# Rework of the w_in projection schedule: partial sums reloaded into PSUM, two stick-breaking gate chunks folded into the early visits, first adaLN sums and late vector loads rearranged

A Trainium2 kernel in Tile, reviewed for correctness before it was run.

## The reference

~~~python
import math
import jax, jax.numpy as jnp
from jax import lax
import numpy as np
D_MODEL = 2048
BATCH = 1
SEQ = 256
DEPTH = 1
MIX_W = D_MODEL // 2
M_HEADS = 4
M_DH = MIX_W // M_HEADS
M_CONV = 4
M_CHUNK = 128
DA_HEADS = 8
DA_DH = MIX_W // (2 * DA_HEADS)
SB_HEADS = 8
SB_DH = MIX_W // SB_HEADS
Q_BLOCK = 128
N_BRANCH = 3
D_FF = ((8 * D_MODEL // 3 + 255) // 256) * 256
FF_CONV = 3
N_MOD = 6
EPS = 1e-6
IN_SIZES = (MIX_W, MIX_W, MIX_W, MIX_W, M_HEADS, M_HEADS,
            MIX_W, MIX_W, MIX_W,
            MIX_W, MIX_W, MIX_W,
            D_MODEL, D_MODEL, D_MODEL)
N_IN = sum(IN_SIZES)
kernel_name = "hybrid_mlstm_diffattn_stickbreak_convffn"
def rmsnorm(x, g):
    xf = x.astype(jnp.float32)
    y = xf * lax.rsqrt(jnp.mean(xf * xf, axis=-1, keepdims=True) + EPS)
    return (y * g.astype(jnp.float32)).astype(x.dtype)
def causal_dwconv(x, w):
    k = w.shape[0]
    return lax.conv_general_dilated(
        x, w[:, None, :].astype(x.dtype), window_strides=(1,), padding=[(k - 1, 0)],
        dimension_numbers=('NWC', 'WIO', 'NWC'), feature_group_count=x.shape[-1])
def split_cols(z, sizes):
    outs, off = [], 0
    for s in sizes:
        outs.append(z[..., off:off + s])
        off += s
    return outs
def to_blocks(t, axis, blk):
    shp = t.shape
    t = t.reshape(shp[:axis] + (shp[axis] // blk, blk) + shp[axis + 1:])
    return jnp.moveaxis(t, axis, 0)
def mlstm_chunkwise(q, k, v, i_pre, f_pre):
    b_, h_, s_, d = q.shape
    q = q * (d ** -0.5)
    logf = jax.nn.log_sigmoid(f_pre)
    xs = (to_blocks(q, 2, M_CHUNK), to_blocks(k, 2, M_CHUNK), to_blocks(v, 2, M_CHUNK),
          to_blocks(i_pre, 2, M_CHUNK), to_blocks(logf, 2, M_CHUNK))
    causal = jnp.tril(jnp.ones((M_CHUNK, M_CHUNK), dtype=bool))
    def step(carry, inp):
        C, n, m = carry
        qc, kc, vc, ic, fc = inp
        b = jnp.cumsum(fc, axis=-1)
        dmat = jnp.where(causal, b[..., :, None] - b[..., None, :] + ic[..., None, :], -jnp.inf)
        m_inter = b + m[..., None]
        m_t = jnp.maximum(jnp.max(dmat, axis=-1), m_inter)
        w = jnp.einsum('bhtd,bhsd->bhts', qc, kc) * jnp.exp(dmat - m_t[..., None])
        decay = jnp.exp(m_inter - m_t)
        num = jnp.einsum('bhts,bhsd->bhtd', w, vc) + decay[..., None] * jnp.einsum('bhtd,bhde->bhte', qc, C)
        den = jnp.sum(w, axis=-1) + decay * jnp.einsum('bhtd,bhd->bht', qc, n)
        h = num / jnp.maximum(jnp.abs(den), jnp.exp(-m_t))[..., None]
        b_last = b[..., -1]
        g = b_last[..., None] - b + ic
        m_new = jnp.maximum(b_last + m, jnp.max(g, axis=-1))
        wk = jnp.exp(g - m_new[..., None])
        carry_decay = jnp.exp(b_last + m - m_new)
        C = carry_decay[..., None, None] * C + jnp.einsum('bhs,bhsd,bhse->bhde', wk, kc, vc)
        n = carry_decay[..., None] * n + jnp.einsum('bhs,bhsd->bhd', wk, kc)
        return (C, n, m_new), h
    init = (jnp.zeros((b_, h_, d, d), jnp.float32), jnp.zeros((b_, h_, d), jnp.float32),
            jnp.zeros((b_, h_), jnp.float32))
    _, hs = lax.scan(step, init, xs)
    return jnp.moveaxis(hs, 0, 2).reshape(b_, h_, s_, d)
def differential_attention(q, k, v, lam):
    b_, h_, _, s_, dh = q.shape
    qb = to_blocks(q, 3, Q_BLOCK)
    key_pos = jnp.arange(s_)
    def block(args):
        qi, idx = args
        q_pos = idx * Q_BLOCK + jnp.arange(Q_BLOCK)
        s = jnp.einsum('bhcqd,bhckd->bhcqk', qi, k).astype(jnp.float32)
        s = jnp.where(key_pos[None, :] <= q_pos[:, None], s, -jnp.inf)
        p = jax.nn.softmax(s, axis=-1)
        a = p[:, :, 0] - lam * p[:, :, 1]
        return jnp.einsum('bhqk,bhkd->bhqd', a.astype(v.dtype), v)
    out = lax.map(block, (qb, jnp.arange(s_ // Q_BLOCK)))
    return jnp.moveaxis(out, 0, 2).reshape(b_, h_, s_, v.shape[-1])
def stick_breaking_attention(q, k, v):
    b_, h_, s_, d = q.shape
    scale = d ** -0.5
    qb = to_blocks(q, 2, Q_BLOCK)
    key_pos = jnp.arange(s_)
    def block(args):
        qi, idx = args
        q_pos = idx * Q_BLOCK + jnp.arange(Q_BLOCK)
        z = jnp.einsum('bhqd,bhkd->bhqk', qi, k).astype(jnp.float32) * scale
        mask = key_pos[None, :] < q_pos[:, None]
        log_1m = jnp.where(mask, jax.nn.log_sigmoid(-z), 0.0)
        suffix = lax.cumsum(log_1m, axis=3, reverse=True) - log_1m
        a = jnp.where(mask, jnp.exp(jax.nn.log_sigmoid(z) + suffix), 0.0)
        return jnp.einsum('bhqk,bhkd->bhqd', a.astype(v.dtype), v)
    out = lax.map(block, (qb, jnp.arange(s_ // Q_BLOCK)))
    return jnp.moveaxis(out, 0, 2).reshape(b_, h_, s_, d)
def setup_inputs(seed: int = 0) -> dict:
    key = jax.random.key(seed)
    ks = jax.random.split(key, 24)
    nrm = jax.random.normal
    L, D = DEPTH, D_MODEL
    return {
        "x": nrm(ks[0], (BATCH, SEQ, D), jnp.float32),
        "c": nrm(ks[1], (BATCH, D), jnp.float32),
        "w_ada": nrm(ks[2], (L, D, N_MOD * D), jnp.float32) * (0.5 * D ** -0.5),
        "b_ada": nrm(ks[3], (L, N_MOD * D), jnp.float32) * 0.02,
        "g_mix": 1.0 + 0.02 * nrm(ks[4], (L, D), jnp.float32),
        "g_ffn": 1.0 + 0.02 * nrm(ks[5], (L, D), jnp.float32),
        "w_in": nrm(ks[6], (L, D, N_IN), jnp.float32) * D ** -0.5,
        "b_gate_if": jnp.concatenate([0.1 * nrm(ks[7], (L, M_HEADS), jnp.float32),
                                      3.0 + 0.5 * nrm(ks[8], (L, M_HEADS), jnp.float32)], axis=-1),
        "w_mconv": nrm(ks[9], (L, M_CONV, 2 * MIX_W), jnp.float32) * M_CONV ** -0.5,
        "g_mout": 1.0 + 0.02 * nrm(ks[10], (L, M_HEADS, M_DH), jnp.float32),
        "g_dq": 1.0 + 0.02 * nrm(ks[11], (L, DA_DH), jnp.float32),
        "g_dk": 1.0 + 0.02 * nrm(ks[12], (L, DA_DH), jnp.float32),
        "lam_q1": 0.1 * nrm(ks[13], (L, DA_DH), jnp.float32),
        "lam_k1": 0.1 * nrm(ks[14], (L, DA_DH), jnp.float32),
        "lam_q2": 0.1 * nrm(ks[15], (L, DA_DH), jnp.float32),
        "lam_k2": 0.1 * nrm(ks[16], (L, DA_DH), jnp.float32),
        "g_dsub": 1.0 + 0.02 * nrm(ks[17], (L, 2 * DA_DH), jnp.float32),
        "w_branch": nrm(ks[18], (L, N_BRANCH, MIX_W, D), jnp.float32) * MIX_W ** -0.5,
        "w_out": nrm(ks[19], (L, D, D), jnp.float32) * D ** -0.5,
        "w_up": nrm(ks[20], (L, D, 2 * D_FF), jnp.float32) * D ** -0.5,
        "w_ffconv": nrm(ks[21], (L, FF_CONV, D_FF), jnp.float32) * FF_CONV ** -0.5,
        "w_down": nrm(ks[22], (L, D_FF, D), jnp.float32) * D_FF ** -0.5,
    }
def reference(x, c, w_ada, b_ada, g_mix, g_ffn, w_in, b_gate_if, w_mconv, g_mout, g_dq, g_dk,
              lam_q1, lam_k1, lam_q2, lam_k2, g_dsub, w_branch, w_out, w_up, w_ffconv, w_down):
    B, S, D = x.shape
    for l in range(DEPTH):
        mod = (jax.nn.silu(c) @ w_ada[l] + b_ada[l]).reshape(B, N_MOD, 1, D)
        sh1, sc1, gt1, sh2, sc2, gt2 = (mod[:, j] for j in range(N_MOD))
        h = rmsnorm(x, g_mix[l]) * (1.0 + sc1) + sh1
        z = h @ w_in[l]
        (mq, mk, mv, mo, mi, mf, dq, dk, dv, sq, sk, sv,
         gm, gd, gs) = split_cols(z, IN_SIZES)
        mqk = jax.nn.silu(causal_dwconv(jnp.concatenate([mq, mk], axis=-1), w_mconv[l]))
        mq, mk = mqk[..., :MIX_W], mqk[..., MIX_W:]
        heads_m = lambda t: t.reshape(B, S, M_HEADS, M_DH).transpose(0, 2, 1, 3).astype(jnp.float32)
        i_pre = (mi + b_gate_if[l, :M_HEADS]).transpose(0, 2, 1).astype(jnp.float32)
        f_pre = (mf + b_gate_if[l, M_HEADS:]).transpose(0, 2, 1).astype(jnp.float32)
        hm = mlstm_chunkwise(heads_m(mq), heads_m(mk), heads_m(mv), i_pre, f_pre)
        hm = rmsnorm(hm.transpose(0, 2, 1, 3), g_mout[l]).astype(x.dtype)
        out_m = hm.reshape(B, S, MIX_W) * jax.nn.sigmoid(mo)
        lam_init = 0.8 - 0.6 * math.exp(-0.3 * l)
        lam = (jnp.exp(jnp.sum(lam_q1[l] * lam_k1[l])) - jnp.exp(jnp.sum(lam_q2[l] * lam_k2[l]))
               + lam_init).astype(jnp.float32)
        qd = rmsnorm(dq.reshape(B, S, DA_HEADS, 2, DA_DH), g_dq[l]) * (DA_DH ** -0.5)
        kd = rmsnorm(dk.reshape(B, S, DA_HEADS, 2, DA_DH), g_dk[l])
        vd = dv.reshape(B, S, DA_HEADS, 2 * DA_DH).transpose(0, 2, 1, 3)
        od = differential_attention(qd.transpose(0, 2, 3, 1, 4), kd.transpose(0, 2, 3, 1, 4), vd, lam)
        od = rmsnorm(od.transpose(0, 2, 1, 3), g_dsub[l]) * (1.0 - lam_init)
        out_d = od.reshape(B, S, MIX_W)
        heads_s = lambda t: t.reshape(B, S, SB_HEADS, SB_DH).transpose(0, 2, 1, 3)
        osb = stick_breaking_attention(heads_s(sq), heads_s(sk), heads_s(sv))
        out_s = osb.transpose(0, 2, 1, 3).reshape(B, S, MIX_W)
        merged = (jax.nn.sigmoid(gm) * (out_m @ w_branch[l, 0])
                  + jax.nn.sigmoid(gd) * (out_d @ w_branch[l, 1])
                  + jax.nn.sigmoid(gs) * (out_s @ w_branch[l, 2]))
        x = x + gt1 * (merged @ w_out[l])
        h = rmsnorm(x, g_ffn[l]) * (1.0 + sc2) + sh2
        hid = h @ w_up[l]
        gate = causal_dwconv(hid[..., :D_FF], w_ffconv[l])
        x = x + gt2 * ((jax.nn.silu(gate) * hid[..., D_FF:]) @ w_down[l])
    return x
_drawn_inputs = setup_inputs
def setup_inputs(seed=0):
    import zlib
    import numpy as np
    out = dict(_drawn_inputs(seed))
    spreads = {}
    factors = {'g_mix': 8.0,
     'g_ffn': 8.0,
     'g_mout': 8.0,
     'g_dq': 8.0,
     'g_dk': 8.0,
     'lam_q1': 8.0,
     'lam_k1': 8.0,
     'lam_q2': 8.0,
     'lam_k2': 8.0,
     'g_dsub': 8.0}
    for name, (base, spread) in spreads.items():
        noise = np.random.default_rng([zlib.crc32(name.encode()), seed]).standard_normal(out[name].shape)
        drawn = base * np.exp(spread * noise) if base else spread * noise
        out[name] = __import__('jax').numpy.asarray(drawn.astype(out[name].dtype))
    for name, factor in factors.items():
        out[name] = (out[name] * factor).astype(out[name].dtype)
    return out
~~~

## The kernel before

This version passed the check below.

Parts that the change does not touch are left out, as marked.

~~~python
import math
from collections import deque
from contextlib import ExitStack, nullcontext
import concourse.bass as bass
import concourse.tile as tile
from concourse import mybir
from concourse.masks import make_identity
from concourse._compat import with_exitstack
F32 = mybir.dt.float32
F32R = mybir.dt.float32r
AF = mybir.ActivationFunctionType
ALU = mybir.AluOpType
AX = mybir.AxisListType
PSUM = bass.MemoryType.PSUM
P = 128
S = 256
NT = S // P
D = 2048
KD = D // P
MW = 1024
KM = MW // P
DFF = 5632
MH = 4
MDH = 256
HEADS = 8
EPS = 1e-6
LAM_INIT = 0.8 - 0.6 * math.exp(-0.3 * 0)
BIG = 3.0e38
C_MQ, C_MK, C_MV, C_MO = 0, 1024, 2048, 3072
C_IF = 4096
C_SQ, C_SK, C_SV = 7176, 8200, 9224
C_GM, C_GD, C_GS = 10248, 12296, 14344
# ... lines 33 to 39 left out
):
# ... lines 41 to 44 left out
    const = ctx.enter_context(tc.tile_pool(name="const", bufs=1))
    slots = ctx.enter_context(tc.tile_pool(name="slots", bufs=1))
    rawp = ctx.enter_context(tc.tile_pool(name="rawp", bufs=3))
    adap = ctx.enter_context(tc.tile_pool(name="adap", bufs=3))
    hip = ctx.enter_context(tc.tile_pool(name="hip", bufs=4))
    lop = ctx.enter_context(tc.tile_pool(name="lop", bufs=4))
    tmp = ctx.enter_context(tc.tile_pool(name="tmp", bufs=2))
    gp = ctx.enter_context(tc.tile_pool(name="gp", bufs=3, space=PSUM))
    mx = ctx.enter_context(tc.tile_pool(name="mx", bufs=4, space=PSUM))
    adaps = ctx.enter_context(tc.tile_pool(name="adaps", bufs=1, space=PSUM))
    def slot(i, name):
        n = NT * MH * (MDH + 1) + 8 if i == 2 else 2048
        return slots.tile([P, n], F32, tag=f"s{i}", name=name)
    def bank(name):
        return mx.tile([P, 512], F32, tag="mx", name=name)
    def wide(name):
        return tmp.tile([P, 512], F32, tag="wide", name=name, bufs=3)
    def sidewide(name):
        return tmp.tile([P, 512], F32, tag="sidewide", name=name, bufs=4)
    def small(name):
        return tmp.tile([P, 256], F32, tag="small", name=name, bufs=3)
    V, A, T = nc.vector, nc.scalar, nc.tensor
    ident = const.tile([P, P], F32, name="ident")
    make_identity(nc, ident)
    ones = const.tile([P, P], F32, name="ones")
    nc.gpsimd.memset(ones, 1.0)
    ones_r = const.tile([P, P], F32R, name="ones_r")
    A.copy(ones_r, ones)
    def masked(name, base, fill, chan, step, cmp):
        m = const.tile([P, P], F32, name=name)
# ... lines 75 to 79 left out
    tri = const.tile([P, P], F32R, name="tri")
    A.copy(tri, tri_f)
    mstrict = masked("mstrict", 1.0, 0.0, -1, 1, ALU.is_gt)
    mcausal = masked("mcausal", 1.0, 0.0, -1, 1, ALU.is_ge)
    mdiff = masked("mdiff", BIG, -BIG, 1, -1, ALU.is_ge)
    eps_c = const.tile([P, 1], F32, name="eps_c")
    nc.gpsimd.memset(eps_c, EPS)
    rows = slot(2, "rows")
    crow, csig, rowsA = rows[0:KD, 0:P], rows[0:KD, P:2 * P], rows[0:80, 2 * P:3 * P]
    nc.sync.dma_start(crow, c[0].rearrange("(k p) -> k p", p=P))
    A.activation(csig, crow, AF.Sigmoid)
    b_rows = b_ada[0].rearrange("(k p) -> k p", p=P)
    nc.scalar.dma_start(rowsA[0:16], g_mix[0].rearrange("(k p) -> k p", p=P))
# ... lines 93 to 95 left out
    root = const.tile([P, 1], F32, name="root")
    A.activation(root, eps_c, AF.Sqrt)
    pc, pg = bank("pc"), bank("pg")
    T.transpose(pc[:, 0:KD], csig, ident[:KD, :KD])
    ccol = const.tile([P, KD], F32, name="ccol")
    V.tensor_copy(ccol, pc[:, 0:KD])
    pe = T.transpose(pg[:, 0:80], rowsA, ident[:80, :80])
    colsA = const.tile([P, 80], F32, name="colsA")
# ... lines 104 to 106 left out
    for b_c in (bsc1_c, bsc2_c):
        V.tensor_scalar(b_c, b_c, 1.0, None, ALU.add)
    NF = DFF // P
    cols = const.tile([P, 223], F32, name="cols")
    gffn_c, gmout_c = cols[:, 0:16], cols[:, 16:24]
    gsub_c, gdq_c, gdk_c = cols[:, 24:25], cols[:, 25:26], cols[:, 26:27]
    mconv_c = cols[:, 27:91]
    ffconv_c = cols[:, 91:223]
    bif = const.tile([MH, 2], F32, name="bif")
    nlam = const.tile([P, 1], F32, name="nlam")
    def late_vectors():
        rows = slot(3, "rows2")
        rowsB, rowsC = rows[0:27, 0:P], rows[0:64, P:2 * P]
        rowsD = rows[0:NF, 2 * P:5 * P].rearrange("k (j p) -> k j p", j=3)
        def ld(*args):
            with tc.issue_after(state["load"].ins):
                nc.gpsimd.dma_start(*args)
        ld(rowsB[0:16], g_ffn[0].rearrange("(k p) -> k p", p=P))
        ld(rowsB[16:24], g_mout[0].rearrange("h (k p) -> (h k) p", p=P))
        ld(rowsB[24:25], g_dsub)
        for r in range(2):
            ld(rowsB[25:26, r * 64:(r + 1) * 64], g_dq)
            ld(rowsB[26:27, r * 64:(r + 1) * 64], g_dk)
        ld(rowsC, w_mconv[0].rearrange("j (k p) -> (j k) p", p=P))
        ld(rowsD, w_ffconv[0].rearrange("j (k p) -> k j p", p=P))
        ld(bif, b_gate_if.rearrange("o (g h) -> h (o g)", h=MH))
        lamv = rows[0:1, 640:896].rearrange("o (v d) -> o v d", v=4)
        for i, lv in enumerate((lam_q1, lam_k1, lam_q2, lam_k2)):
            ld(lamv[:, i, :], lv)
        yield
        pv = adaps.tile([P, 512], F32, tag="adaps", name="pv")
        T.transpose(pv[:, 0:27], rowsB, ident[:27, :27])
        T.transpose(pv[:, 27:91], rowsC, ident[:64, :64])
        for j in range(3):
            T.transpose(pv[:, 91 + NF * j:91 + NF * (j + 1)], rowsD[:, j, :], ident[:NF, :NF])
        A.copy(cols, pv[:, 0:223])
        yield
        V.tensor_scalar(gsub_c, gsub_c, 1.0 - LAM_INIT, None, ALU.mult)
        V.tensor_scalar(gdq_c, gdq_c, 64.0 ** -0.5, None, ALU.mult)
        lp = rows[0:1, 896:1024].rearrange("o (v d) -> o v d", v=2)
        V.tensor_tensor(lp, lamv[:, 0::2, :], lamv[:, 1::2, :], ALU.mult)
        ls = const.tile([1, 2], F32, name="ls")
        V.tensor_reduce(ls, lp, AX.X, ALU.add)
        A.activation(ls, ls, AF.Exp)
        nl = const.tile([1, 1], F32, name="nl")
        V.scalar_tensor_tensor(nl, ls[:, 1:2], -LAM_INIT, ls[:, 0:1], ALU.add, ALU.subtract)
        yield
        plam = adaps.tile([P, 512], F32, tag="adaps", name="plam")
        T.matmul(plam[:, 0:1], lhsT=ones[0:1, :], rhs=nl, start=True, stop=True)
        V.tensor_copy(nlam, plam[:, 0:1])
    def spin(n, pb=None):
        if pb is None:
            pb = gp.tile([P, 512], F32, tag="gp", name="spin")
        for _ in range(n):
            m = T.matmul(pb.rearrange("p (a b) -> p a b", a=4), lhsT=ones_r,
                         rhs=ones_r.unsqueeze(1).broadcast_to([P, 4, P]), start=True, stop=True)
        return m
    side = deque()
    ada = deque()
    state = {"ada": 0.0, "side": 0.0, "split": None, "load": None, "hold": None, "h": 0, "started": False}
    def pump(queue, n):
        done = 0
        while queue and done < n:
            try:
                next(queue[0])
                done += 1
            except StopIteration:
                queue.popleft()
    def drain(queue):
        pump(queue, 1 << 30)
    rates = {"ada": 0.0, "side": 1.0}
    def tick():
        for key, queue in (("ada", ada), ("side", side)):
            state[key] += rates[key]
            n = int(state[key])
            state[key] -= n
            pump(queue, n)
    def ada_mac(accs, raw, kt0, nk):
        for k in range(nk):
            kt = kt0 + k
            acc = accs[kt % len(accs)]
            if kt < len(accs):
                V.tensor_scalar(acc, raw[:, k, :], ccol[:, kt:kt + 1], None, ALU.mult)
            else:
                state["mac"] = V.scalar_tensor_tensor(acc, raw[:, k, :], ccol[:, kt:kt + 1], acc, ALU.mult, ALU.add)
    def partition_sums(acc):
        pm = adaps.tile([P, 512], F32, tag="adaps", name="pm")
        for k in range(4):
            T.transpose(pm[:, k * P:(k + 1) * P], acc[:, k * P:(k + 1) * P], ident)
        sums = tmp.tile([P, 4], F32, tag="sums", name="sums")
        V.tensor_reduce(sums, pm.rearrange("p (k f) -> p k f", k=4), AX.X, ALU.add)
        return sums
    def ada_sums(accs, k0, nk):
        pm = adaps.tile([P, 512], F32, tag="adaps", name="pm")
        for i, acc in enumerate(accs):
            for k in range(2 * nk):
                m = T.matmul(pm[:, k:k + 1], lhsT=acc[:, k * P:(k + 1) * P], rhs=ones[:, 0:1],
                             start=k + i == 0, stop=i == len(accs) - 1, skip_group_check=True)
        if k0 == 0:
            with tc.issue_after(m.ins):
                spin(4)
        ks = slice(k0, k0 + nk)
        V.tensor_tensor(b1[:, ks], pm[:, 0:nk], bsh1_c[:, ks], ALU.add)
        V.tensor_tensor(a1[:, ks], pm[:, nk:2 * nk], bsc1_c[:, ks], ALU.add)
        V.tensor_tensor(a1[:, ks], a1[:, ks], gmix_c[:, ks], ALU.mult)
        make_h(k0, k0 + nk)
    def ada_first(k0):
        accs = [adap.tile([P, 512], F32, tag="acc", name="acc", bufs=2)]
        if k0 == 0:
            accs.append(sidewide("acc2"))
        for q in range(4):
            raw = rawp.tile([P, 4, 512], F32, tag="raw", name="raw")
            step = 2 if k0 == 0 and q == 3 else 4
            for j in range(0, 4, step):
                for i in range(2):
                    r0, c0 = q * 512 + j * P, i * D + k0 * P
                    with tc.issue_after(state["load"].ins) if k0 else nullcontext():
                        load = nc.sync.dma_start(raw[:, j:j + step, i * 256:(i + 1) * 256],
                                                 w_ada[r0:r0 + step * P, c0:c0 + 256].rearrange("(k p) f -> p k f", p=P))
            if k0 == 0:
                state["load"] = load
            with tc.issue_after(state["first"].ins) if k0 == 2 and q == 0 else nullcontext():
                ada_mac(accs, raw, 4 * q, 4)
            yield
        ada_sums(accs, k0, 2)
    def ada_quad(k0, acc):
        for q in range(8):
            raw = rawp.tile([P, 2, 1024], F32, tag="raw", name="raw4")
            for i in range(2):
                r0, c0 = q * 256, i * D + k0 * P
                with tc.issue_after(state["load"].ins):
                    nc.sync.dma_start(raw[:, :, i * 512:(i + 1) * 512],
                                      w_ada[r0:r0 + 256, c0:c0 + 512].rearrange("(k p) f -> p k f", p=P))
            for k in range(2):
                ada_mac([acc], raw[:, k:k + 1, :], 2 * q + k, 1)
                yield
        ada_sums([acc], k0, 4)
    def ada_late(comp, g):
        acc = adap.tile([P, 512], F32, tag="acc", name="acc", bufs=2)
        c0 = comp * D + g * 512
        for q in range(8):
            raw = adap.tile([P, 2, 512], F32, tag="ada", name="araw")
            with tc.issue_after(state["load"].ins):
                nc.sync.dma_start(raw, w_ada[q * 256:(q + 1) * 256, c0:c0 + 512].rearrange("(k p) f -> p k f", p=P))
            with tc.issue_after(state["split"].ins):
                ada_mac([acc], raw, 2 * q, 2)
            yield acc
    def ada_columns(comp, bcol, dst, gcol=None):
        for g in range(4):
            for acc in ada_late(comp, g):
                yield
            pm = partition_sums(acc)
            ks = slice(4 * g, 4 * g + 4)
            V.tensor_tensor(dst[:, ks], pm[:, 0:4], bcol[:, ks], ALU.add)
            if gcol is not None:
                V.tensor_tensor(dst[:, ks], dst[:, ks], gcol[:, ks], ALU.mult)
    def ada_row(comp, dst):
        for g in range(4):
            for acc in ada_late(comp, g):
                yield
            br = adap.tile([P, 2, 512], F32, tag="ada", name="br")[:, 0, :]
# ... lines 268 to 270 left out
            pr = adaps.tile([P, 512], F32, tag="adaps", name="pr")
            parts = adap.tile([P, 2, 512], F32R, tag="ada", name="parts")
            split(parts[:, 0, :], parts[:, 1, :], acc)
            for i in range(2):
                T.matmul(pr, lhsT=ones_r, rhs=parts[:, i, :], start=i == 0, stop=i == 1)
            A.copy(dst[:, g * 512:(g + 1) * 512], pr)
    a1 = const.tile([P, KD], F32, name="a1")
    b1 = const.tile([P, KD], F32, name="b1")
    a2 = const.tile([P, KD], F32, name="a2")
    b2 = const.tile([P, KD], F32, name="b2")
    def weights(rows, nk, n, hold=None):
        if nk == 2:
            raw = adap.tile([P, 2, 512], F32, tag="ada", name="raw2")
        else:
            raw = rawp.tile([P, 4, 512], F32, tag="raw", name="raw")
        with tc.issue_after(state["load"].ins) if not state["started"] else nullcontext():
            state["started"] = True
            state["load"] = nc.sync.dma_start(raw[:, :nk, :n], rows.rearrange("(k p) f -> p k f", p=P))
        his, los = [], []
        for k0 in range(0, nk, 2):
            hi = hip.tile([P, 2, 512], F32R, tag="hi", name="hi")
            lo = lop.tile([P, 2, 512], F32R, tag="lo", name="lo")
            A.copy(hi[:, :, :n], raw[:, k0:k0 + 2, :n])
            with tc.issue_after(hold.ins) if hold else nullcontext():
                state["split"] = V.tensor_tensor(lo[:, :, :n], raw[:, k0:k0 + 2, :n], hi[:, :, :n].bitcast(F32),
                                                 ALU.subtract)
            his.append(hi)
            los.append(lo)
        return his, los
    def gemm(orient, act, W, row0, col0, n, kt0, kt1, hold=None, hold_all=False, acc=None):
        started = set() if acc is None or kt0 == 0 else {0, 1}
        if orient == "H":
            acc = [p.tile([P, 512], F32, tag=g, name="acch") for p, g in ((gp, "gp"), (mx, "mx"), (mx, "mx"), (gp, "gp"))]
        elif acc is None:
            acc = [gp.tile([P, 512], F32, tag="gp", name="gp") for _ in range(2)]
        ah, al = act if orient != "H" else (act, None)
        nt = 2 if orient == "T" else n // P
        per = 2 if orient == "F" else 1
        flip = orient == "H" and (kt1 - kt0) % 8 == 0
        def mms(t, ks, s0, wh, wl, part=None):
            if orient == "T":
                o, sl = acc[t][:, :n], slice(t * P, (t + 1) * P)
            elif orient == "H":
                sl = slice(t * P, (t + 1) * P)
                both = (wh, 2 * S), (wl, S)
                for w, m in (both[::-1] if flip else both) if part is None else both[part:part + 1]:
                    for k in ks:
                        start = t not in started
                        started.add(t)
                        T.matmul(acc[t][:, 0:m], lhsT=w[k // 2][:, k % 2, sl], rhs=ah(s0 + k)[:, 0:m], start=start,
                                 stop=s0 + k == kt1 - 1 and w is (wh if flip else wl), skip_group_check=True)
                return
            else:
                o, sl = acc[t // 2][:, (t % 2) * S:(t % 2 + 1) * S], slice(t * P, (t + 1) * P)
            for w, acts in ((wh, (ah, al)), (wl, (ah,))):
                for k in ks:
                    wk = w[k // 2][:, k % 2, :]
                    for a in acts:
                        b = t // per
                        start = b not in started
                        started.add(b)
                        kw = dict(start=start, stop=s0 + k == kt1 - 1 and w is wl, skip_group_check=True)
                        if orient == "T":
                            T.matmul(o, lhsT=a(s0 + k)[:, sl], rhs=wk[:, :n], **kw)
                        else:
                            T.matmul(o, lhsT=wk[:, sl], rhs=a(s0 + k), **kw)
        for s0 in range(kt0, kt1, 4):
            nk = min(4, kt1 - s0)
            r0 = row0 + s0 * P
            wh, wl = weights(W[r0:r0 + nk * P, col0:col0 + n], nk, n, hold if s0 > kt0 or hold_all else None)
            last = s0 + nk >= kt1
            if orient == "H" and not last:
                odd = (s0 - kt0) // 4 % 2
                for part in (odd, 1 - odd):
                    for t in range(nt):
                        mms(t, range(nk), s0, wh, wl, part)
            else:
                for ks in ([range(nk)] if last else [range(k0, k0 + 2) for k0 in range(0, nk, 2)]):
                    for t in range(nt):
                        mms(t, ks, s0, wh, wl)
            if not last:
                tick()
        return acc
    def split(hi, lo, src):
        A.copy(hi, src)
        return V.tensor_tensor(lo, src, hi.bitcast(F32), ALU.subtract)
    h1 = [slots.tile([P, KD // 2, 2 * S], F32R, tag=t, name="h1") for t in ("hh", "hl")]
    h1act = lambda kt: h1[kt // 8][:, kt % 8, :]
    hact = (lambda kt: h1act(kt)[:, 0:S], lambda kt: h1act(kt)[:, S:2 * S])
    xnT = [slot(8, "xnT0"), slot(9, "xnT1")]
    xnT_k = lambda kt: xnT[kt // 8][:, (kt % 8) * S:(kt % 8 + 1) * S]
    def load_x():
        xt = []
        for tt in range(NT):
            t = slot(3 + tt, f"x{tt}")
            nc.sync.dma_start(t, x2d[tt * P:(tt + 1) * P, :])
            xt.append(t)
        return xt
    def norm_x(xt):
        ss = const.tile([P, NT], F32, name="ss1")
        sqd = slot(0, "sqd")
        for tt in range(NT):
            A.activation(sqd, xt[tt], AF.Square, accum_out=ss[:, tt:tt + 1])
        A.activation(ss, ss, AF.Sqrt, scale=1.0 / D, bias=eps_c)
        V.reciprocal(ss, ss)
        for tt in range(NT):
            A.activation(xt[tt], xt[tt], AF.Copy, scale=ss[:, tt:tt + 1])
        with tc.issue_after(pe.ins):
            m = spin(14)
        for k2 in range(KD // 2):
            pb = bank("pxt")
            for j in range(2):
                for tt in range(NT):
                    k = 2 * k2 + j
                    with tc.issue_after(m.ins):
                        last = T.transpose(pb[:, j * S + tt * P:j * S + (tt + 1) * P], xt[tt][:, k * P:(k + 1) * P], ident)
            with tc.issue_after(last.ins):
                m = spin(2 if k2 < KD // 2 - 1 else 5)
            A.copy(xnT[k2 // 4][:, (k2 % 4) * 512:(k2 % 4 + 1) * 512], pb)
    def make_h(kt0, kt1):
        ts = []
        for kt in range(kt0, kt1):
            t = small("ht")
            ts.append(t)
            hi, lo = hact[0](kt), hact[1](kt)
            if kt0 == 0:
                A.activation(hi, xnT_k(kt), AF.Identity, scale=a1[:, kt:kt + 1], bias=b1[:, kt:kt + 1])
                V.tensor_scalar(t, xnT_k(kt), a1[:, kt:kt + 1], b1[:, kt:kt + 1], ALU.mult, ALU.add)
                state["split"] = V.tensor_tensor(lo, t, hi.bitcast(F32), ALU.subtract)
            else:
                A.activation(t, xnT_k(kt), AF.Identity, scale=a1[:, kt:kt + 1], bias=b1[:, kt:kt + 1])
                state["split"] = split(hi, lo, t)
        if kt0 == 0:
            state["first"] = state["split"]
        state["h"] = kt1
    xt = load_x()
    h0 = ada_first(0)
    next(h0)
    norm_x(xt)
    for _ in h0:
        state["mac0"] = state["mac"]
    sqT, skT, sv = slot(0, "sqT"), slot(1, "skT"), slot(2, "sv")[:, 0:2048]
    dq, dk, dv = slot(5, "dq"), slot(6, "dk"), slot(7, "dv")
    zif = const.tile([P, NT, 8], F32, name="zif")
    def dest_F(t, ch):
        return lambda b: [(slice(0, 512), t[:, ch * 1024 + b * 512:ch * 1024 + (b + 1) * 512])]
    def dest_T(t, ch):
        return lambda b: [(slice(0, 512), t[:, b * MW + ch * 512:b * MW + (ch + 1) * 512])]
    def dest_D(i):
        def f(b):
            pieces = []
            for lo_, hi_, t in ((0, 8, None), (8, 1032, dq), (1032, 2056, dk), (2056, 3080, dv)):
                s_, e_ = max(lo_, i * 440), min(hi_, (i + 1) * 440)
                if s_ >= e_:
                    continue
                if t is None:
                    d = zif[:, b, s_:e_]
                else:
                    d = t[:, b * MW + s_ - lo_:b * MW + e_ - lo_]
                pieces.append((slice(s_ - i * 440, e_ - i * 440), d))
            return pieces
        return f
    first = []
    for ch in range(2):
        first.append(("F", C_SQ + ch * 512, 512, dest_F(sqT, ch), 128.0 ** -0.5))
    for ch in range(2):
        first.append(("F", C_SK + ch * 512, 512, dest_F(skT, ch), 1.0))
    for ch in range(2):
        first.append(("T", C_SV + ch * 512, 512, dest_T(sv, ch), 1.0))
    for i in range(7):
        first.append(("T", C_IF + 440 * i, 440, dest_D(i), 1.0))
    def shaped(src, dst):
        return src.rearrange("p (a b) -> p a b", a=dst.shape[1]) if len(dst.shape) == 3 else src
    def partial(ci, kt0, kt1):
        orient, col0, n, dest, scale = first[ci]
        while state["h"] < kt1:
            pump(ada, 1)
        if kt0 == 0 and ci == 0:
            state["first"], done = state["mac0"], state["first"]
        pin = kt0 == 0 and ci < 2
        if kt0 == 0 and ci < 2:
            kept[ci] = [bank("kept"), bank("kept")]
        acc = gemm(orient, hact, w_in, 0, col0, n, kt0, kt1, hold=state["first"] if pin else None, hold_all=pin,
                   acc=kept.get(ci))
        if kt0 == 0 and ci == 0:
            state["first"] = done
        for b in range(2):
            for cs, d in dest(b):
                if ci in kept:
                    if kt1 == KD:
                        A.activation(d, shaped(acc[b][:, cs], d), AF.Copy, scale=scale)
                elif kt0 == 0:
                    A.activation(d, shaped(acc[b][:, cs], d), AF.Copy, scale=scale)
                else:
                    V.scalar_tensor_tensor(d, shaped(acc[b][:, cs], d), scale, d, ALU.mult, ALU.add)
        tick()
    kept = {}
    quads = slot(4, "quads")
    ada.append(ada_first(2))
    ada.extend(ada_quad(k0, quads[:, (i % 2) * 1024:(i % 2 + 1) * 1024]) for i, k0 in enumerate((4, 8, 12)))
    done = [0] * 13
    def visit(cis, kt1, rate):
        rates["ada"] = rate
        for ci in cis:
            partial(ci, done[ci], kt1)
            done[ci] = kt1
    visit(range(0, 9), 2, 0.72)
    visit(range(9, 13), 4, 2.1)
    visit(range(0, 9), 4, 1.1)
    side.append(late_vectors())
    rates["side"] = 0.4
    visit(range(0, 10), 8, 1.72)
    visit(range(10, 13), 12, 1.36)
    visit(range(0, 7), 12, 1.36)
    drain(ada)
    drain(side)
    def stick():
        oh = slots.tile([P, KM, S], F32R, tag="s3", name="osh")
        ol = slots.tile([P, KM, S], F32R, tag="s4", name="osl")
        stick.out = (lambda kt: oh[:, kt, :], lambda kt: ol[:, kt, :])
        ez = slot(9, "ez")
        z, e, spB = ez[:, 0:768], ez[:, 768:1536], ez[:, 1536:1792]
        pairs = lambda t: t.rearrange("p (j s) -> p j s", j=2)
        m2 = mstrict.unsqueeze(1).broadcast_to([P, 2, P])
        for h in range(0, HEADS, 2):
            pzA, pzB = bank("pzA"), bank("pzB")
            for j in range(2):
                hs = (h + j) * S
                T.matmul(pzA[:, j * S:(j + 1) * S], lhsT=skT[:, hs:hs + P], rhs=sqT[:, hs:hs + S],
                         start=True, stop=True)
                T.matmul(pzB[:, j * P:(j + 1) * P], lhsT=skT[:, hs + P:hs + S], rhs=sqT[:, hs + P:hs + S],
                         start=True, stop=True)
            V.tensor_copy(z[:, 0:512], pzA)
            V.tensor_copy(z[:, 512:768], pzB[:, 0:256])
            A.activation(e, z, AF.Abs)
            yield
            A.activation(e, e, AF.Exp, scale=-1.0)
            A.activation(e, e, AF.Ln, bias=1.0)
            yield
            spA = sidewide("spA")
            V.scalar_tensor_tensor(spA, z[:, 0:512], 0.0, e[:, 0:512], ALU.max, ALU.add)
            V.scalar_tensor_tensor(spB, z[:, 512:768], 0.0, e[:, 512:768], ALU.max, ALU.add)
# ... lines 513 to 515 left out
            hiA, loA, hlB = (tmp.tile([P, 512], F32R, tag="sidewide", name=n, bufs=4) for n in ("hiA", "loA", "hlB"))
# ... lines 517 to 521 left out
            puA, puB = bank("puA"), bank("puB")
            T.matmul(puA, lhsT=tri, rhs=hiA, start=True, stop=False, skip_group_check=True)
            T.matmul(puA, lhsT=tri, rhs=loA, start=False, stop=False, skip_group_check=True)
            T.matmul(puB[:, 0:256], lhsT=tri, rhs=hiB, start=True, stop=False)
            T.matmul(puB[:, 0:256], lhsT=tri, rhs=loB, start=False, stop=True)
            T.matmul(pairs(puA)[:, :, P:S], lhsT=ones_r, rhs=pairs(hiB), start=False, stop=False, skip_group_check=True)
            T.matmul(pairs(puA)[:, :, P:S], lhsT=ones_r, rhs=pairs(loB), start=False, stop=True, skip_group_check=True)
            V.tensor_tensor(z[:, 0:512], z[:, 0:512], puA, ALU.subtract)
            V.tensor_tensor(z[:, 512:768], z[:, 512:768], puB[:, 0:256], ALU.subtract)
# ... lines 531 to 545 left out
    def diff():
        sq = slot(2, "dsq")[:, 0:2048]
        rs = const.tile([P, 2, NT, 16], F32, name="rs")
# ... lines 549 to 574 left out
        for h in range(HEADS):
            hs = h * S
            sc, nm = [], tmp.tile([P, 2, 2], F32, tag="nm", name="nm")
            sm = tmp.tile([P, 2, 2], F32, tag="sm", name="sm")
# ... lines 579 to 618 left out
        oh = slots.tile([P, KM, S], F32R, tag="s6", name="odh")
        ol = slots.tile([P, KM, S], F32R, tag="s7", name="odl")
        diff.out = (lambda kt: oh[:, kt, :], lambda kt: ol[:, kt, :])
        sq2 = slot(0, "dsq2")
        ro = const.tile([P, NT * HEADS], F32, name="ro")
# ... lines 624 to 651 left out
    def mlstm(mqT, mkT, sig):
# ... lines 653 to 676 left out
        M = gr[0:MH, 5 * S:6 * S]
# ... lines 678 to 685 left out
        a_c = const.tile([P, NT, MH], F32, name="a_c")
        em_c = const.tile([P, NT, MH], F32, name="em_c")
# ... lines 688 to 692 left out
        den = const.tile([P, NT, MH], F32, name="den")
        ssq = const.tile([P, NT, MH], F32, name="ssq")
# ... lines 695 to 729 left out
        V.tensor_tensor(ssq, ssq, den, ALU.mult)
        A.activation(ssq, ssq, AF.Sqrt, scale=1.0 / MDH, bias=eps_c)
        V.reciprocal(ssq, ssq)
        V.tensor_tensor(ssq, ssq, den, ALU.mult)
# ... lines 734 to 740 left out
        oh = slots.tile([P, KM, S], F32R, tag="s1", name="omh")
        ol = slots.tile([P, KM, S], F32R, tag="s5", name="oml")
        mlstm.out = (lambda kt: oh[:, kt, :], lambda kt: ol[:, kt, :])
        yield from to_features(num, oh, ol, lambda h: gmout_c[:, h:h + 1])
    mg = []
    def gates(col_g, ch, dst):
        acc = gemm("T", hact, w_in, 0, col_g + ch * 512, 512, 0, KD)
        for tt in range(NT):
            A.activation(dst[tt], acc[tt], AF.Sigmoid)
        tick()
    def mg_of(ch):
        o = (ch % 2) * 512
        return [mg[ch // 2][:, tt * 1024 + o:tt * 1024 + o + 512] for tt in range(NT)]
    def branch(bi, col_g, act, order):
        for ch in range(4):
            if order == 0:
                sg = mg_of(ch)
            else:
                sg = [wide("sg"), wide("sg")]
                gates(col_g, ch, sg)
            accb = gemm("T", act, w_branch[bi], 0, ch * 512, 512, 0, KM)
            for tt in range(NT):
                d = mg_of(ch)[tt]
                V.tensor_tensor(sg[tt], accb[tt], sg[tt], ALU.mult)
                if order:
                    V.tensor_tensor(d, d, sg[tt], ALU.add)
            if order == 2:
                for k2 in range(2):
                    pb = bank("pmg")
                    for tt in range(NT):
                        for j in range(2):
                            k = 2 * k2 + j
                            T.transpose(pb[:, j * S + tt * P:j * S + (tt + 1) * P], mg_of(ch)[tt][:, k * P:(k + 1) * P],
                                        ident)
                    h0 = (ch % 2) * 4 + 2 * k2
                    split(mgh[ch // 2][:, h0:h0 + 2, :], mgl[ch // 2][:, h0:h0 + 2, :],
                          pb.rearrange("p (a t) -> p a t", a=2))
            tick()
    rates["ada"] = 0.0
    def ada_rest():
        yield from ada_columns(3, bsh2_c, b2)
        yield from ada_columns(4, bsc2_c, a2, gffn_c)
    ada.append(ada_rest())
    rates["side"] = 2.4
    for ci in range(13):
        partial(ci, done[ci], 16)
        if ci == 5:
            side.append(stick())
    rates["side"] = 2.0
    rates["ada"] = 0.9
    mg.append(slot(8, "mg0"))
    for ch in range(2):
        gates(C_GS, ch, mg_of(ch))
    drain(side)
    mg.append(slot(9, "mg1"))
    side.append(diff())
    rates["side"] = 2.9
    for ch in range(2, 4):
        gates(C_GS, ch, mg_of(ch))
    branch(2, C_GS, stick.out, 0)
    sig = slot(5, "sig")
    rates["ada"] = 1.2
    for ch in range(2):
        acc = gemm("T", hact, w_in, 0, C_MO + ch * 512, 512, 0, KD)
        for tt in range(NT):
            A.activation(sig[:, tt * MW + ch * 512:tt * MW + (ch + 1) * 512], acc[tt], AF.Sigmoid)
        tick()
    drain(side)
    mv = slots.tile([P, NT, MH, MDH + 1], F32, tag="s2", name="mv")
    nc.gpsimd.memset(mv[:, :, :, MDH:MDH + 1], 1.0)
    for ch in range(2):
        acc = gemm("T", hact, w_in, 0, C_MV + ch * 512, 512, 0, KD)
        for tt in range(NT):
            A.copy(mv[:, tt, 2 * ch:2 * ch + 2, 0:MDH], acc[tt].rearrange("p (h d) -> p h d", h=2))
        tick()
    mqT, mkT = slot(3, "mqT"), slot(4, "mkT")
    rates["ada"] = 0.2
    for t, col0, f0 in ((mqT, C_MQ, 0), (mkT, C_MK, 8)):
        for ch in range(2):
            acc = gemm("H", h1act, w_in, 0, col0 + ch * 512, 512, 0, KD)
            y = t[:, ch * 1024:(ch + 1) * 1024]
            sums = [sidewide("msum"), sidewide("msum")]
            for f in range(4):
                src = sums[f // 2][:, (f % 2) * S:(f % 2 + 1) * S]
                A.copy(src, acc[f][:, S:2 * S])
                V.tensor_tensor(src, acc[f][:, 0:S], src, ALU.add)
                yf = y[:, f * S:(f + 1) * S]
                wc = lambda j: mconv_c[:, j * 16 + f0 + ch * 4 + f:j * 16 + f0 + ch * 4 + f + 1]
                A.activation(yf, src, AF.Copy, scale=wc(3))
                for sft in (1, 2, 3):
                    V.scalar_tensor_tensor(yf[:, sft:S], src[:, 0:S - sft], wc(3 - sft), yf[:, sft:S],
                                           ALU.mult, ALU.add)
            for b in range(2):
                sg = wide("sg")
                yb = y[:, b * 512:(b + 1) * 512]
                A.activation(sg, yb, AF.Sigmoid)
                V.tensor_tensor(yb, yb, sg, ALU.mult)
            tick()
    side.append(mlstm(mqT, mkT, sig))
    rates["side"] = 2.0
    rates["ada"] = 0.9
    branch(1, C_GD, diff.out, 1)
    drain(side)
    mgh = [slots.tile([P, 8, S], F32R, tag=f"s{i}", name=f"mgh{i}") for i in (3, 4)]
    mgl = [slots.tile([P, 8, S], F32R, tag=f"s{i}", name=f"mgl{i}") for i in (6, 7)]
    gt1 = slot(0, "gt1")
    ada.append(ada_row(2, gt1))
    rates["ada"] = 1.4
# ... lines 849 to 855 left out
    ss2 = const.tile([P, NT, 4], F32, name="ss2")
    r2 = const.tile([P, NT], F32, name="r2")
    dg = []
    for ch in range(4):
# ... lines 860 to 878 left out
        for tt in range(NT):
            last = ch == 3 and tt == 1
            if last:
                pz = gp.tile([P, 512], F32, tag="gp", name="spin")
# ... lines 883 to 901 left out
    h2 = [slots.tile([P, KD // 2, 2 * S], F32R, tag=t, name="h2") for t in ("hh", "hl")]
# ... lines 903 to 919 left out
    NCH = DFF // 512
    for half, (c0, c1) in enumerate(((0, 6), (6, NCH))):
        ath = [slots.tile([P, 8, S], F32R, tag=f"s{i}", name=f"ath{i}") for i in (0, 3, 4)]
        atl = [slots.tile([P, 8, S], F32R, tag=f"s{i}", name=f"atl{i}") for i in (5, 6, 7)]
# ... lines 924 to 968 left out
_INS = ['x', 'c', 'w_ada', 'b_ada', 'g_mix', 'g_ffn', 'w_in', 'b_gate_if', 'w_mconv', 'g_mout', 'g_dq', 'g_dk',
        'lam_q1', 'lam_k1', 'lam_q2', 'lam_k2', 'g_dsub', 'w_branch', 'w_out', 'w_up', 'w_ffconv', 'w_down']
_OUTS = [((1, 256, 2048), 'float32')]
def kernel(**inputs):
# ... lines 973 to 979 left out
    for name in _INS:
        a = _np.ascontiguousarray(inputs[name])
        arrays[f"in_{name}_dram"] = a
        args.append(nc.dram_tensor(f"in_{name}_dram", a.shape, _mybir.dt.from_np(a.dtype), kind="ExternalInput").ap())
    for i, (shape, dtype) in enumerate(_OUTS):
        dt = _mybir.dt.from_np(_np.dtype(dtype))
        args.append(nc.dram_tensor(f"out_{i}_dram", shape, dt, kind="ExternalOutput").ap())
# ... lines 987 to 992 left out
~~~

## The change

The change moves the first two chunks of the `C_GS` gate projection into the K-sliced visits, so that the tensor engine has more work while the adaLN columns are still arriving. Intermediate visits no longer add on VectorE, except for chunks 6 and 8 in the visit to kt 4. ScalarE copies the running sum into PSUM, the matmuls accumulate onto it, and ScalarE copies it out. A small filler matmul covers the unused columns of 440-wide chunks so that a bank's written bits stay complete for later reloads. The last two rows of the first adaLN block go straight through the tensor engine, warm-up matmuls are trimmed, and the late vectors move to `sidewide` tiles so that slot 3 can hold `gsp`.

~~~diff
--- before.py
+++ after.py
@@ -114,11 +114,11 @@
     ffconv_c = cols[:, 91:223]
     bif = const.tile([MH, 2], F32, name="bif")
     nlam = const.tile([P, 1], F32, name="nlam")
     def late_vectors():
-        rows = slot(3, "rows2")
+        rows, rows3 = sidewide("rows2"), sidewide("rows3")
         rowsB, rowsC = rows[0:27, 0:P], rows[0:64, P:2 * P]
-        rowsD = rows[0:NF, 2 * P:5 * P].rearrange("k (j p) -> k j p", j=3)
+        rowsD = rows3[0:NF, 0:3 * P].rearrange("k (j p) -> k j p", j=3)
         def ld(*args):
             with tc.issue_after(state["load"].ins):
                 nc.gpsimd.dma_start(*args)
         ld(rowsB[0:16], g_ffn[0].rearrange("(k p) -> k p", p=P))
@@ -129,9 +129,9 @@
             ld(rowsB[26:27, r * 64:(r + 1) * 64], g_dk)
         ld(rowsC, w_mconv[0].rearrange("j (k p) -> (j k) p", p=P))
         ld(rowsD, w_ffconv[0].rearrange("j (k p) -> k j p", p=P))
         ld(bif, b_gate_if.rearrange("o (g h) -> h (o g)", h=MH))
-        lamv = rows[0:1, 640:896].rearrange("o (v d) -> o v d", v=4)
+        lamv = rows[0:1, 2 * P:4 * P].rearrange("o (v d) -> o v d", v=4)
         for i, lv in enumerate((lam_q1, lam_k1, lam_q2, lam_k2)):
             ld(lamv[:, i, :], lv)
         yield
         pv = adaps.tile([P, 512], F32, tag="adaps", name="pv")
@@ -142,9 +142,9 @@
         A.copy(cols, pv[:, 0:223])
         yield
         V.tensor_scalar(gsub_c, gsub_c, 1.0 - LAM_INIT, None, ALU.mult)
         V.tensor_scalar(gdq_c, gdq_c, 64.0 ** -0.5, None, ALU.mult)
-        lp = rows[0:1, 896:1024].rearrange("o (v d) -> o v d", v=2)
+        lp = rows3[0:1, 3 * P:4 * P].rearrange("o (v d) -> o v d", v=2)
         V.tensor_tensor(lp, lamv[:, 0::2, :], lamv[:, 1::2, :], ALU.mult)
         ls = const.tile([1, 2], F32, name="ls")
         V.tensor_reduce(ls, lp, AX.X, ALU.add)
         A.activation(ls, ls, AF.Exp)
@@ -156,8 +156,9 @@
         V.tensor_copy(nlam, plam[:, 0:1])
     def spin(n, pb=None):
         if pb is None:
             pb = gp.tile([P, 512], F32, tag="gp", name="spin")
+        m = None
         for _ in range(n):
             m = T.matmul(pb.rearrange("p (a b) -> p a b", a=4), lhsT=ones_r,
                          rhs=ones_r.unsqueeze(1).broadcast_to([P, 4, P]), start=True, stop=True)
         return m
@@ -195,14 +196,15 @@
             T.transpose(pm[:, k * P:(k + 1) * P], acc[:, k * P:(k + 1) * P], ident)
         sums = tmp.tile([P, 4], F32, tag="sums", name="sums")
         V.tensor_reduce(sums, pm.rearrange("p (k f) -> p k f", k=4), AX.X, ALU.add)
         return sums
-    def ada_sums(accs, k0, nk):
+    def ada_sums(acc, k0, nk, rows=()):
         pm = adaps.tile([P, 512], F32, tag="adaps", name="pm")
-        for i, acc in enumerate(accs):
+        cols = [(r, ccol[:, kt:kt + 1]) for r, kt in rows] + [(acc, ones[:, 0:1])]
+        for i, (r, col) in enumerate(cols):
             for k in range(2 * nk):
-                m = T.matmul(pm[:, k:k + 1], lhsT=acc[:, k * P:(k + 1) * P], rhs=ones[:, 0:1],
-                             start=k + i == 0, stop=i == len(accs) - 1, skip_group_check=True)
+                m = T.matmul(pm[:, k:k + 1], lhsT=r[:, k * P:(k + 1) * P], rhs=col,
+                             start=k + i == 0, stop=i == len(cols) - 1, skip_group_check=True)
         if k0 == 0:
             with tc.issue_after(m.ins):
                 spin(4)
         ks = slice(k0, k0 + nk)
@@ -210,11 +212,10 @@
         V.tensor_tensor(a1[:, ks], pm[:, nk:2 * nk], bsc1_c[:, ks], ALU.add)
         V.tensor_tensor(a1[:, ks], a1[:, ks], gmix_c[:, ks], ALU.mult)
         make_h(k0, k0 + nk)
     def ada_first(k0):
-        accs = [adap.tile([P, 512], F32, tag="acc", name="acc", bufs=2)]
-        if k0 == 0:
-            accs.append(sidewide("acc2"))
+        acc = adap.tile([P, 512], F32, tag="acc", name="acc", bufs=2)
+        rows = []
         for q in range(4):
             raw = rawp.tile([P, 4, 512], F32, tag="raw", name="raw")
             step = 2 if k0 == 0 and q == 3 else 4
             for j in range(0, 4, step):
@@ -225,11 +226,13 @@
                                                  w_ada[r0:r0 + step * P, c0:c0 + 256].rearrange("(k p) f -> p k f", p=P))
             if k0 == 0:
                 state["load"] = load
             with tc.issue_after(state["first"].ins) if k0 == 2 and q == 0 else nullcontext():
-                ada_mac(accs, raw, 4 * q, 4)
-            yield
-        ada_sums(accs, k0, 2)
+                own = 2 if k0 == 0 and q == 3 else 0
+                ada_mac([acc], raw, 4 * q, 4 - own)
+                rows = [(raw[:, j, :], 4 * q + j) for j in range(4 - own, 4)]
+            yield
+        ada_sums(acc, k0, 2, rows)
     def ada_quad(k0, acc):
         for q in range(8):
             raw = rawp.tile([P, 2, 1024], F32, tag="raw", name="raw4")
             for i in range(2):
@@ -239,9 +242,9 @@
                                       w_ada[r0:r0 + 256, c0:c0 + 512].rearrange("(k p) f -> p k f", p=P))
             for k in range(2):
                 ada_mac([acc], raw[:, k:k + 1, :], 2 * q + k, 1)
                 yield
-        ada_sums([acc], k0, 4)
+        ada_sums(acc, k0, 4)
     def ada_late(comp, g):
         acc = adap.tile([P, 512], F32, tag="acc", name="acc", bufs=2)
         c0 = comp * D + g * 512
         for q in range(8):
@@ -331,8 +334,11 @@
                         started.add(b)
                         kw = dict(start=start, stop=s0 + k == kt1 - 1 and w is wl, skip_group_check=True)
                         if orient == "T":
                             T.matmul(o, lhsT=a(s0 + k)[:, sl], rhs=wk[:, :n], **kw)
+                            if start and n < 512 and kt0 == 0:
+                                T.matmul(acc[t][:, n:512], lhsT=ones_r, rhs=ones_r[:, 0:512 - n], start=False,
+                                         stop=True, skip_group_check=True)
                         else:
                             T.matmul(o, lhsT=wk[:, sl], rhs=a(s0 + k), **kw)
         for s0 in range(kt0, kt1, 4):
             nk = min(4, kt1 - s0)
@@ -375,18 +381,19 @@
         V.reciprocal(ss, ss)
         for tt in range(NT):
             A.activation(xt[tt], xt[tt], AF.Copy, scale=ss[:, tt:tt + 1])
         with tc.issue_after(pe.ins):
-            m = spin(14)
+            pz = gp.tile([P, 512], F32, tag="gp", name="spin")
+            m = spin(14, pz)
         for k2 in range(KD // 2):
             pb = bank("pxt")
             for j in range(2):
                 for tt in range(NT):
                     k = 2 * k2 + j
                     with tc.issue_after(m.ins):
                         last = T.transpose(pb[:, j * S + tt * P:j * S + (tt + 1) * P], xt[tt][:, k * P:(k + 1) * P], ident)
             with tc.issue_after(last.ins):
-                m = spin(2 if k2 < KD // 2 - 1 else 5)
+                m = spin(1 if k2 == KD // 2 - 1 else 0, pz) or last
             A.copy(xnT[k2 // 4][:, (k2 % 4) * 512:(k2 % 4 + 1) * 512], pb)
     def make_h(kt0, kt1):
         ts = []
         for kt in range(kt0, kt1):
@@ -438,8 +445,11 @@
     for ch in range(2):
         first.append(("T", C_SV + ch * 512, 512, dest_T(sv, ch), 1.0))
     for i in range(7):
         first.append(("T", C_IF + 440 * i, 440, dest_D(i), 1.0))
+    gsp = slot(3, "gsp")
+    for ch in range(2):
+        first.append(("T", C_GS + ch * 512, 512, dest_T(gsp, ch), 1.0))
     def shaped(src, dst):
         return src.rearrange("p (a b) -> p a b", a=dst.shape[1]) if len(dst.shape) == 3 else src
     def partial(ci, kt0, kt1):
         orient, col0, n, dest, scale = first[ci]
@@ -449,40 +459,49 @@
             state["first"], done = state["mac0"], state["first"]
         pin = kt0 == 0 and ci < 2
         if kt0 == 0 and ci < 2:
             kept[ci] = [bank("kept"), bank("kept")]
+        acc = kept.get(ci)
+        put = acc is None and 0 < kt0 and kt1 < KD and not (kt1 == 4 and ci in (6, 8))
+        if put:
+            acc = [gp.tile([P, 512], F32, tag="gp", name="gp") for _ in range(2)]
+            for b in range(2):
+                for cs, d in dest(b):
+                    A.copy(shaped(acc[b][:, cs], d), d)
         acc = gemm(orient, hact, w_in, 0, col0, n, kt0, kt1, hold=state["first"] if pin else None, hold_all=pin,
-                   acc=kept.get(ci))
+                   acc=acc)
         if kt0 == 0 and ci == 0:
             state["first"] = done
         for b in range(2):
             for cs, d in dest(b):
                 if ci in kept:
                     if kt1 == KD:
                         A.activation(d, shaped(acc[b][:, cs], d), AF.Copy, scale=scale)
-                elif kt0 == 0:
-                    A.activation(d, shaped(acc[b][:, cs], d), AF.Copy, scale=scale)
+                elif kt0 == 0 or put:
+                    A.copy(d, shaped(acc[b][:, cs], d))
                 else:
                     V.scalar_tensor_tensor(d, shaped(acc[b][:, cs], d), scale, d, ALU.mult, ALU.add)
+                    if ci > 12:
+                        A.activation(mg_of(ci - 13)[b], d, AF.Sigmoid)
         tick()
     kept = {}
     quads = slot(4, "quads")
     ada.append(ada_first(2))
     ada.extend(ada_quad(k0, quads[:, (i % 2) * 1024:(i % 2 + 1) * 1024]) for i, k0 in enumerate((4, 8, 12)))
-    done = [0] * 13
+    done = [0] * 15
     def visit(cis, kt1, rate):
         rates["ada"] = rate
         for ci in cis:
             partial(ci, done[ci], kt1)
             done[ci] = kt1
     visit(range(0, 9), 2, 0.72)
-    visit(range(9, 13), 4, 2.1)
-    visit(range(0, 9), 4, 1.1)
+    visit(range(9, 15), 4, 1.5)
+    visit(range(0, 9), 4, 0.78)
     side.append(late_vectors())
     rates["side"] = 0.4
-    visit(range(0, 10), 8, 1.72)
-    visit(range(10, 13), 12, 1.36)
-    visit(range(0, 7), 12, 1.36)
+    visit([13, 14, *range(0, 10)], 8, 1.45)
+    visit([*range(10, 13)], 8, 1.36)
+    visit([13, 14, *range(0, 7)], 12, 1.36)
     drain(ada)
     drain(side)
     def stick():
         oh = slots.tile([P, KM, S], F32R, tag="s3", name="osh")
@@ -781,17 +800,15 @@
         yield from ada_columns(3, bsh2_c, b2)
         yield from ada_columns(4, bsc2_c, a2, gffn_c)
     ada.append(ada_rest())
     rates["side"] = 2.4
-    for ci in range(13):
+    mg.append(slot(8, "mg0"))
+    for ci in (13, 14, *range(13)):
         partial(ci, done[ci], 16)
         if ci == 5:
             side.append(stick())
-    rates["side"] = 2.0
+            rates["ada"] = 0.5
     rates["ada"] = 0.9
-    mg.append(slot(8, "mg0"))
-    for ch in range(2):
-        gates(C_GS, ch, mg_of(ch))
     drain(side)
     mg.append(slot(9, "mg1"))
     side.append(diff())
     rates["side"] = 2.9
~~~

## The check

The check is the build for the chip, then a run in the instruction-level simulator with its race detector on. The run must end, and the outputs must be finite and agree with the reference within bounds. The ways it can end:

A. it passes
B. a data race: two accesses to the same memory (SBUF, PSUM or DRAM) that nothing orders, a PSUM bank conflict among them
C. a semaphore race: a wait that different increments can meet, or an increment or clear that is not ordered with a wait and can change what the wait sees
D. deadlock or hang: instructions wait on each other for ever, whether the build finds the cycle, the simulator stops, or the run times out
E. NaN or inf turns up in an output or on the way
F. wrong values: finite, but they differ from the reference by more than the check allows
G. a read of memory that was never written or still holds another tile's data, or an access out of bounds
H. the build refuses the kernel: no space, an operand or instruction that the hardware rules do not allow, or a check of the builder such as low-precision accumulation
I. the chip stops the program with an error

## The review, before the run

**Least trusted: the PSUM reload in `partial`.** With `put`, ScalarE writes the old sum (`A.copy(shaped(acc[b][:, cs], d), d)`). `gemm` then gets a non-None `acc` with `kt0 > 0`, so `started` is `{0, 1}` and every matmul has `start=False`. The Trainium skill's PSUM page says ScalarE writes do not touch the written bits. It also says a start matmul clears the bits of the whole 2 KiB bank, and that a non-start matmul overwrites where the bit is clear. Each reload is therefore right only if the bank's last start group, with its followers, set every column that the reload uses.

The bits of the three `gp` banks, in order:
- Visit 0..8 to kt 2: `F` chunks and 512-wide `T` chunks set all 512 columns. Chunks 6..8 (n=440) get the filler into `acc[t][:, n:512]`, since `kt0 == 0`. Complete.
- Visit 9..14 to kt 4: again `kt0 == 0`. Complete.
- Visit 0..8, kt 2 to 4: chunks 2..5 reload 512 columns onto complete banks. Safe.
- Chunk 6 is excluded by `not (kt1 == 4 and ci in (6, 8))`. Its `acc` is None, so `started` is empty and it issues `start=True` with n=440 and `kt0 == 2`. The filler test `start and n < 512 and kt0 == 0` is false. Columns 440..511 of two banks are left clear.
- Chunk 7 reloads 440 columns with no start, so it repairs nothing above 440.
- Chunk 8 repeats chunk 6 on two banks. Under rotation (6: 0,1; 7: 2,0; 8: 1,2) all three banks now have 440..511 clear. Under any assignment at least two do.
- The next `gp` user is chunk 13, kt 4 to 8: `put` is true and n=512. It takes two of three banks, so at least one is incomplete. The first matmul overwrites the seed in columns 440..511, and the sum over kt 0..3 is lost there. Under rotation, chunk 14 loses its first token tile's tail as well.

No spin repairs the banks in between. `ada_sums` spins only for `k0 == 0`, and the later quads use `adaps`. The bank-wide clear is not in doubt: the `F` path starts once per bank and relies on it for its second 256 columns, and that path passed before.

**Size of the error.** `g_mix` is scaled by 8, so the gate pre-activations have spread near 8. Losing 4 of 16 K tiles is an error of spread near 4, before `AF.Sigmoid`. It hits about 72 columns of `gsp` for all tokens, and 72 more for half of them. Through `branch(2, ...)` and `w_out` this reaches every output column at a few percent. The values stay finite, and the hi/lo splits suggest tight bounds.

**Checked and found safe**
- Later reloads: chunks 13 and 14 rewrite the banks fully, and no start group runs until kt1 = 16, where `put` is false.
- `kept` chunks 0 and 1 never reload, so dropping `scale` in `A.copy` touches only scale-1.0 chunks.
- `late_vectors`: `rows2` uses 0..255 plus `lamv` 256..511; `rows3` uses 0..383 plus `lp` 384..511. No overlap, and two of four `sidewide` slots.
- `ada_first(0)`: kt 14 and 15 enter via `ccol`, kt 0..13 via `acc`; one start clears the bank, so the other columns overwrite first. The raw tile stays live, with three `rawp` slots.
- Slot 3: `x0`, then `gsp`, then `osh`; `stick` is appended at ci 5, after chunks 13 and 14 finish. Slot 8: `xnT0` is done after `drain(ada)`, before `mg0` is written.
- `spin(0, pz) or last` returns a usable instruction.
- Seeds, matmuls and evacuations share tracked tiles, so Tile orders them. Evacuation does not depend on the next chunk's slots, so no slot cycle appears.
- Filler shapes: lhsT [128,128], rhs [128,72], one bank, both float32r.
- `mg_of(ci - 13)[b]` matches the 512-wide halves of `mg0`.

Chances: A 11%, B 2%, C 1%, D 4%, E 1%, F 76%, G 2%, H 2%, I 1%.

Forecast: F.

## The result

The version gave wrong values.

~~~text
output 0 (1, 256, 2048): relative error 9.356e-02 (under 2e-2 is asked for); farthest at (0, 72, 1596): 15.113527297973633 for 35.20255661010742
~~~

## Why

**The fault.** A matmul with `start=True` that covers only 440 of a bank's 512 columns leaves the other 72 written bits clear. A later visit then uses that bank to reload a 512-wide sum. Three changed pieces meet:

- `put = acc is None and 0 < kt0 and kt1 < KD and not (kt1 == 4 and ci in (6, 8))`
- `if start and n < 512 and kt0 == 0:`, the guard on the filler matmul
- the new chunks 13 and 14, 512 wide, which lead the next visit: `visit([13, 14, *range(0, 10)], 8, 1.45)`

The rule is on the Trainium skill's PSUM page. A start matmul clears the bits of its whole 2 KiB bank. ScalarE writes never set a bit. A matmul without start adds where the bit is set and overwrites where it is clear.

**Order of events.**

1. In `visit(range(0, 9), 2, 0.72)` and `visit(range(9, 15), 4, 1.5)`, `kt0` is 0. Every group in the `gp` banks sets all 512 columns, the 440-wide ones with the filler's help.
2. In `visit(range(0, 9), 4, 0.78)`, chunk 6 has `kt0` = 2 and `put` false. `gemm` gets `acc=None`, `started` is empty, and its first matmul per bank has `start=True` with n = 440. The filler guard fails because `kt0` is 2. Columns 440..511 stay clear in two banks.
3. Chunk 7 reloads and accumulates 440 columns without a start, so it repairs nothing there. Chunk 8 repeats chunk 6.
4. `gp` has three banks. Chunks 6 and 8 leave at least two incomplete under any slot choice, and all three if slots rotate.
5. Chunk 13 (kt 4 to 8) takes two of the three, so at least one is incomplete. `A.copy(shaped(acc[b][:, cs], d), d)` places the sum of kt 0..3 in all 512 columns. The first matmul overwrites it in columns 440..511, and `A.copy(d, shaped(acc[b][:, cs], d))` stores the truncated sum in `gsp`.

Four of sixteen K tiles are lost for those gate columns. The damage passes through `AF.Sigmoid`, `branch(2, C_GS, stick.out, 0)` and the output projection, which mixes it into every output column. Finite wrong values and a relative error of 9.356e-02 fit this. The farthest element lies in token tile 0, which under rotation is hit in both chunks.

**Repair (none shown; not run).** The smallest is to drop `and kt0 == 0` from the filler guard. Chunks 6 and 8 would then set columns 440..511 right after their start, and every later reload would find a complete bank. The filler would also run in the last visits, into columns nobody reads.

Removing `and not (kt1 == 4 and ci in (6, 8))` is another candidate (not run). Chunks 6 and 8 would then reload instead of starting, and no start group would run in the `gp` banks between the complete visits and kt1 = 16. Either removes the cause in this schedule rather than hiding it, but reloads still depend on the bank's history.

The `late_vectors` move, the `ada_sums` and `ada_first` rewrite, the shorter spins and the `mg0` move have no part in it.

**Not settled.** The message does not say which banks or gate columns were wrong, nor whether chunk 14 or a later chunk also lost data. It does not exclude a second, smaller error.

## On a chip

Yes, it would do harm: by the Trainium skill's PSUM page the chip keeps the same written bits, ScalarE writes do not set them, and a matmul without start overwrites where they are clear. The sums would be lost with no error raised. This rests on the skill page and the code; nothing was run on a chip.

## The review in hindsight

The review named the cause and the right letter. The deciding step was to follow the written bits of the three `gp` banks visit by visit instead of asking only whether the reload is ordered. That showed that chunks 6 and 8 start a 440-wide group at `kt0` = 2, where the filler guard is false, just before the 512-wide chunk 13 reloads.

Two statements were looser than the rest. "Later reloads: chunks 13 and 14 rewrite the banks fully" holds under rotation. Under another slot choice a bank could be skipped by both and spoil a later chunk, which only adds to the damage. "A few percent" was also a little low against the measured 9.356e-02.

## What to carry to other kernels

When a kernel seeds PSUM from ScalarE or VectorE and then accumulates without a start, find the last start group (or 1- or 2-byte transpose, which clears the bits and sets none) that can have used that physical bank before it and check that the matmuls or fp32 transposes from there on wrote every column the seed will use, in every 32-partition quadrant of the seed. A narrower start group clears bits beyond its own width. When a filler repairs this, compare its guard with every path that can issue a start, including exceptions made for a few chunks.
